# A change to a kernel

A Trainium2 kernel in Tile. Each change is traced through the code before it is run; then its result is given, and at the end why.

## The inputs

From the reference program:

~~~python
D_MODEL = 1024
BATCH = 1
SEQ = 4096
DEPTH = 1
DEC_BATCH = 1
DEC_SEQ = 1024
PAST_LEN = 128
N_MEM = 256
HEAD_DIM = 64
D_HY = 384
N_ATT_HEADS = 6
D_ATT = N_ATT_HEADS * HEAD_DIM
N_MEM_HEADS = 4
D_MEM = N_MEM_HEADS * HEAD_DIM
D_MIX = D_HY + D_ATT + D_MEM
D_IN = 3 * D_HY + 3 * D_ATT + D_MEM + D_MIX
FILTER_BANDS = 16
FILTER_EMB = 1 + 2 * FILTER_BANDS
FILTER_HIDDEN = 64
DECAY_TARGET = 1e-2
FAST_DECAY_PCT = 0.3
SLOW_DECAY_PCT = 1.5
DILATED_CONFIGS = ((128, 1), (512, 4), (2048, 16))
N_BUCKETS = 32
MAX_DISTANCE = 1024
RMS_EPS = 1e-6
NEG_INF = -1e30
kernel_name = 'hymba_hyena_dilated_memxattn_encoder'
_drawn_inputs = setup_inputs
def setup_inputs(seed: int = 0) -> dict:
    key = jax.random.key(seed)
    ks = jax.random.split(key, 24)
    f32 = jnp.float32
    nrm = lambda k, shape, s: jax.random.normal(k, shape, f32) * s
    gain = lambda k, shape: 1.0 + 0.02 * jax.random.normal(k, shape, f32)
    return {
        'x_prompt': jax.random.normal(ks[0], (BATCH, SEQ, D_MODEL), f32),
        'x_sample': jax.random.normal(ks[1], (DEC_BATCH, DEC_SEQ, D_MODEL), f32),
        'mem_prompt': jax.random.normal(ks[2], (BATCH, N_MEM, D_MODEL), f32),
        'mem_sample': jax.random.normal(ks[3], (DEC_BATCH, N_MEM, D_MODEL), f32),
        'norm_in': gain(ks[4], (DEPTH, D_MODEL)),
        'w_in': nrm(ks[5], (DEPTH, D_MODEL, D_IN), D_MODEL ** -0.5),
        'hy_conv_w': nrm(ks[6], (DEPTH, 3, 3 * D_HY), 3 ** -0.5),
        'hy_conv_b': nrm(ks[7], (DEPTH, 3 * D_HY), 0.02),
        'hy_filt_w1': nrm(ks[8], (DEPTH, FILTER_EMB, FILTER_HIDDEN), FILTER_EMB ** -0.5),
        'hy_filt_b1': nrm(ks[9], (DEPTH, FILTER_HIDDEN), 0.02),
        'hy_filt_freq': gain(ks[10], (DEPTH, FILTER_HIDDEN)),
        'hy_filt_w2': nrm(ks[11], (DEPTH, FILTER_HIDDEN, FILTER_HIDDEN), FILTER_HIDDEN ** -0.5),
        'hy_filt_b2': nrm(ks[12], (DEPTH, FILTER_HIDDEN), 0.02),
        'hy_filt_w3': nrm(ks[13], (DEPTH, FILTER_HIDDEN, 2 * D_HY), FILTER_HIDDEN ** -0.5),
        'hy_skip': nrm(ks[14], (DEPTH, D_HY), 1.0),
        'att_q_norm': gain(ks[15], (DEPTH, HEAD_DIM)),
        'att_k_norm': gain(ks[16], (DEPTH, HEAD_DIM)),
        'mem_norm': gain(ks[17], (DEPTH, D_MODEL)),
        'w_mem_kv': nrm(ks[18], (DEPTH, D_MODEL, 2 * D_MEM), D_MODEL ** -0.5),
        'mem_q_norm': gain(ks[19], (DEPTH, HEAD_DIM)),
        'mem_k_norm': gain(ks[20], (DEPTH, HEAD_DIM)),
        'w_out': nrm(ks[21], (DEPTH, D_MIX, D_MODEL), D_MIX ** -0.5),
        'rel_bias': nrm(ks[22], (N_BUCKETS, N_ATT_HEADS), 0.1),
    }
def setup_inputs(seed=0):
    import zlib
    import numpy as np
    out = dict(_drawn_inputs(seed))
    spreads = {}
    factors = {'norm_in': 3.165,
     'hy_conv_b': 3.739,
     'hy_filt_b1': 4.713,
     'hy_filt_freq': 6.913,
     'hy_filt_b2': 4.14,
     'att_q_norm': 49.01,
     'att_k_norm': 38.614,
     'mem_norm': 21.779,
     'mem_q_norm': 22.235,
     'mem_k_norm': 22.53,
     'rel_bias': 64.0}
    for name, (base, spread) in spreads.items():
        noise = np.random.default_rng([zlib.crc32(name.encode()), seed]).standard_normal(out[name].shape)
        drawn = base * np.exp(spread * noise) if base else spread * noise
        out[name] = __import__('jax').numpy.asarray(drawn.astype(out[name].dtype))
    for name, factor in factors.items():
        out[name] = (out[name] * factor).astype(out[name].dtype)
    return out
~~~

## The kernel

This version passes the check below. Parts that the changes do not touch are left out, as marked.

~~~python
import math
from contextlib import ExitStack
import numpy as np
import concourse.bass as bass
import concourse.tile as tile
from concourse import mybir
from concourse._compat import with_exitstack
from concourse.bass_isa import ReduceOp
from concourse.masks import make_identity
F32 = mybir.dt.float32
F32R = mybir.dt.float32r
F16 = mybir.dt.float16
I32 = mybir.dt.int32
AF = mybir.ActivationFunctionType
ALU = mybir.AluOpType
AX = mybir.AxisListType
PSUM = bass.MemoryType.PSUM
DRAM = bass.MemoryType.DRAM
P = 128
DM = 1024
KC = DM // P
DH = 384
H = 6
HM = 4
E = 64
NMEM = 256
EPS = 1e-6
NEG = -1e30
CONFIGS = ((128, 1), (512, 4), (2048, 16))
C_QH, C_QL, C_MQ, C_K = 0, 768, 1152, 1664
ROW = C_K + 768
E1 = E + 1
VH = H * E1
VW = VH + DH
YW = VH + H
N1 = 128
TWO_PI = 2.0 * math.pi
MAGIC = 12582912.0
def _split16(a):
    a = np.asarray(a, np.float64)
    hi = a.astype(np.float16)
    lo = (a - hi.astype(np.float64)).astype(np.float16)
    return hi, lo
def shape_constants(L):
    f32 = np.float32
    N = 2 * L
    NB = N // N1
# ... lines 48 to 59 left out
    def w_of(k1):
        ph = -TWO_PI * ((np.outer(n2, k2) / NB) % 1.0 + ((n2[:, None] * k1) % N) / N)
        return np.cos(ph), np.sin(ph)
    def real_of(k1):
        wr, wi = w_of(k1)
        m = np.block([[wr, wi], [-wi, wr]])
        mx = np.block([[-wi, wr], [-wr, -wi]])
        mi = np.block([[wr.T, -wi.T], [wi.T, wr.T]]) * 0.5
        md = np.block([[wr, wr], [-wi, -wi]]), np.block([[wi, wi], [wr, wr]])
        return m, mx, mi, md
    q = P // (2 * NB)
    G = -(-K1 // q)
    mats = np.zeros((G, P, 3, 2, P), np.float16)
    mdup = np.zeros((G, P, 2, 2, P), np.float16)
    for g in range(G):
        for l in range(q):
            k1 = q * g + l
            if k1 >= K1:
                continue
            s = slice(2 * NB * l, 2 * NB * (l + 1))
            m, mx, mi, md = real_of(k1)
            for j, a in enumerate((m, mx, mi)):
# ... lines 82 to 100 left out
def common_constants():
# ... lines 102 to 114 left out
    c["delta"] = np.ascontiguousarray(np.tile(np.abs(lin)[None, :], (P, 1)))
    rel = np.arange(3 * P) - 191
    one = np.zeros((32, 3, 3 * P), np.float32)
# ... lines 118 to 126 left out
    c["mask"] = np.tile(np.where(np.abs(rel) <= 64, 0.0, NEG).astype(np.float32)[None], (P, 1))
# ... lines 128 to 130 left out
def weave(tc, *streams):
    live = [[g, float(w), 0.0, p] for g, w, p in streams]
    while live:
        s = min(live, key=lambda v: v[2] / v[1])
        tc.cur_priority = s[3]
        try:
            s[2] += next(s[0])
        except StopIteration:
            live.remove(s)
        s[3] = tc.cur_priority
class Layer:
    def __init__(self, ctx, tc, x, out, seqs):
        self.tc, self.nc = tc, tc.nc
        self.x, self.out, self.seqs = x, out, seqs
        self.const = ctx.enter_context(tc.tile_pool(name="const", bufs=1))
        self.dram = ctx.enter_context(tc.tile_pool(name="dram", bufs=1, space=DRAM))
        self.hts, self.rows, self.vrows = {}, {}, {}
        self.yc, self.ym, self.gt = {}, {}, {}
        self.s_d, self.x0_d, self.as_d, self.bs, self.cv = {}, {}, {}, {}, {}
        self.kmT, self.vm, self.rn = {}, {}, {}
    def ld(self, out, in_):
        self.nc.sync.dma_start(out=out, in_=in_)
    def st(self, out, in_):
        self.nc.sync.dma_start(out=out, in_=in_)
    def rsqrt(self, pool, v, n, tag):
        nc = self.nc
        y = pool.tile([P, n], F32, tag=tag + "y", name="rs_y")
        t = pool.tile([P, n], F32, tag=tag + "t", name="rs_t")
        nc.vector.reciprocal(t, v)
        nc.scalar.activation(out=y, in_=t, func=AF.Sqrt)
        nc.vector.tensor_tensor(out=t, in0=y, in1=y, op=ALU.mult)
        nc.vector.scalar_tensor_tensor(out=t, in0=t, scalar=-0.5, in1=v, op0=ALU.mult, op1=ALU.mult)
        nc.vector.scalar_tensor_tensor(out=y, in0=t, scalar=1.5, in1=y, op0=ALU.add, op1=ALU.mult)
        return y
    def pow2(self, out, m):
        self.nc.vector.tensor_single_scalar(
            out=out.bitcast(I32), in_=m.bitcast(I32), scalar=0x7F800000, op=ALU.bitwise_and
        )
    def wsplit(self, pool, parts, S, gain=None, tag="ws", bufs=4):
        nc = self.nc
        n = len(parts)
        ws = []
        a = pool.tile([P, 4, 4], F32, tag=tag + "a", name="wsa", bufs=2)
        for j, (src, _, _) in enumerate(parts):
            w = pool.tile([P, KC, P], F32, tag=tag, name="ws", bufs=bufs)
# ... lines 176 to 195 left out
    def wparts(self, src, cols, dst):
        return [
            (src[:, c:c + P].rearrange("(k p) n -> p k n", p=P), dst[:, :, 0, d * P:(d + 1) * P],
             dst[:, :, 1, d * P:(d + 1) * P])
            for d, c in cols
        ]
    def mm3(self, out, lh, ll, rh, rl, n, pick_l, pick_r, cols=512):
        nc = self.nc
        for k in range(n):
            nc.tensor.matmul(out, pick_l(lh, k), pick_r(rh, k), start=(k == 0), stop=False)
            nc.tensor.matmul(out, pick_l(lh, k), pick_r(rl, k), start=False, stop=False)
            nc.tensor.matmul(out, pick_l(ll, k), pick_r(rh, k), start=False, stop=(k == n - 1))
            yield 3 * 0.425 * cols
    def setup(self):
        nc, c, x = self.nc, self.const, self.x
        self.ident = c.tile([P, P], F32, name="ident")
        make_identity(nc, self.ident)
        self.ident16 = c.tile([P, P], F16, name="ident16")
        nc.vector.tensor_copy(self.ident16, self.ident)
        self.ones = c.tile([P, P], F32, name="ones")
        nc.vector.memset(self.ones, 1.0)
        self.g_in = c.tile([P, KC], F32, name="g_in")
        self.ld(self.g_in, x["norm_in"][0].rearrange("(k p) -> p k", p=P))
        self.g_mem = c.tile([P, KC], F32, name="g_mem")
        self.ld(self.g_mem, x["mem_norm"][0].rearrange("(k p) -> p k", p=P))
        self.S_v = c.tile([P, H], F32, name="S_v")
        self.S_mem = c.tile([P, 4], F32, name="S_mem")
        gains = c.tile([P, 4, E], F32, name="gains")
        for i, nm in enumerate(("att_q_norm", "att_k_norm", "mem_q_norm", "mem_k_norm")):
            self.ld(gains[:, i], x[nm][0].partition_broadcast(P))
        self.gk = c.tile([P, 2, E], F32, name="gk")
        nc.vector.tensor_tensor(out=self.gk, in0=gains[:, 0:4:2], in1=gains[:, 1:4:2], op=ALU.mult)
        a = c.tile([P, 2, 4], F32, name="gsc")
# ... lines 229 to 237 left out
        self.lsc = c.tile([P, 2, 3], F32, name="lsc")
# ... lines 239 to 241 left out
        self.dft = c.tile([P, 4, P], F16, name="dft")
        self.ld(self.dft, x["dft"].rearrange("p (a b) -> p a b", a=4))
        self.cinv, self.mgroups = {}, {}
        for i, (off, L) in enumerate(self.seqs):
            self.cinv[i] = c.tile([P, 2, 64], F16, name=f"cinv{i}")
            self.ld(self.cinv[i], x[f"cinv{i}"].rearrange("p (a b) -> p a b", a=2))
            self.kmT[i] = c.tile([P, 2 * HM, NMEM], F16, name=f"kmT{i}")
            self.vm[i] = c.tile([P, 2, HM * E1 + HM * E], F16, name=f"vm{i}")
            self.rows[i] = self.dram.tile([L, ROW], F16, name=f"rows{i}")
            self.vrows[i] = self.dram.tile([L, VW], F16, name=f"vrows{i}")
            self.s_d[i] = self.dram.tile([3, P, L], F32, name=f"s_d{i}")
            self.x0_d[i] = self.dram.tile([3, P, L], F32, name=f"x0_d{i}")
            self.cv[i] = self.dram.tile([3, P, L], F32, name=f"cv{i}")
            NB = 2 * L // N1
            G = -(-65 // (P // (2 * NB)))
            self.as_d[i] = self.dram.tile([P, NB, 768], F16, name=f"as_d{i}")
            self.as_d[i, "k"] = self.dram.tile([P, NB, 768], F16, name=f"as_k{i}")
            self.bs[i] = self.dram.tile([P, G, 768], F16, name=f"bs{i}")
            self.yc[i] = [self.dram.tile([L, YW], F32, name=f"yc{i}_{j}") for j in range(3)]
            self.ym[i] = self.dram.tile([L, 256], F32, name=f"ym{i}")
            self.gt[i] = [self.dram.tile([P, KC, 512], F32, name=f"gt{i}_{b}") for b in range(L // 512)]
            for b in range(L // P):
                self.hts[i, b] = self.dram.tile([P, 16 * P], F16, name=f"hts{i}_{b}")
    def norm_rows(self, pool, src, bufs=2):
        nc = self.nc
        xt = pool.tile([P, DM], F32, tag="xt", name="xt", bufs=bufs + 1)
        self.ld(xt, src)
        sq = pool.tile([P, DM], F32, tag="sq", name="sq", bufs=1)
        v = pool.tile([P, 1], F32, tag="nv", name="nv", bufs=2)
# ... lines 271 to 273 left out
        xn = pool.tile([P, 2, DM], F16, tag="xn", name="xn", bufs=bufs)
# ... lines 275 to 279 left out
    def prep_tile(self, pool, i, b, hT):
        xn = self.norm_rows(pool, self.x[f"x{i}"][b * P:(b + 1) * P, :])
        self.nc.sync.dma_start_transpose(out=hT, in_=xn.rearrange("p a b -> p (a b)"))
        self.st(self.hts[i, b].rearrange("p (a b) -> p a b", a=16), hT)
    def qkv_weights(self, pool, wpool):
        nc = self.nc
        self.wA = wA = pool.tile([P, KC, 2, 1408], F16, name="wA", bufs=1)
# ... lines 287 to 291 left out
        S = pool.tile([P, 11], F32, name="S_w", bufs=1)
        self.S2 = pool.tile([P, 16], F32, name="S2", bufs=1)
        self.Sr = Sr = pool.tile([P, 16], F32, name="Sr", bufs=1)
# ... lines 295 to 300 left out
    def qkv(self, pool, ps):
        nc = self.nc
        wA, S2, Sr = self.wA, self.S2, self.Sr
        tiles = [(i, b) for i, (off, L) in enumerate(self.seqs) for b in range(L // P)]
        groups = ((0, 384), (384, 256), (640, 384), (1024, 384))
        for n, (i, b) in enumerate(tiles):
            h = pool.tile([P, 16, P], F16, tag="hA", name="hA", bufs=3)
            self.ld(h, self.hts[i, b].rearrange("p (a b) -> p a b", a=16))
            zs = pool.tile([P, 1024], F32, tag="zs", name="zs", bufs=2)
            for c0, w in groups:
                z = ps.tile([P, 512], F32, tag="d", name="z", bufs=3)
# ... lines 312 to 319 left out
            sq = pool.tile([P, 1024], F32, tag="sq", name="sq", bufs=1)
            nc.gpsimd.tensor_tensor(out=sq, in0=zs, in1=zs, op=ALU.mult)
            v = pool.tile([P, 16], F32, tag="hv", name="hv", bufs=2)
# ... lines 323 to 333 left out
            rw = pool.tile([P, ROW], F16, tag="rw", name="rw", bufs=2)
# ... lines 335 to 347 left out
            vr = pool.tile([P, VW], F16, tag="vr", name="vr", bufs=2)
# ... lines 349 to 356 left out
    def memory_kv(self, pool, ps):
        nc, x = self.nc, self.x
        wm = pool.tile([P, KC, 2, 512], F16, name="wm", bufs=1)
        S = self.S_mem
        self.wsplit(pool, self.wparts(x["w_mem_kv"][0], [(j, j * P) for j in range(4)], wm), S, self.g_mem)
        Sr = pool.tile([P, 2, 4], F32, name="Srm", bufs=1)
# ... lines 363 to 365 left out
        self.S_vm = self.const.tile([P, HM], F32, name="S_vm")
        for j in range(2):
            nc.vector.tensor_copy(self.S_vm[:, 2 * j:2 * j + 2], S[:, 2 + j:3 + j].to_broadcast([P, 2]))
        for i in range(len(self.seqs)):
            for b in range(2):
                xn = self.norm_rows(pool, x[f"mem{i}"][b * P:(b + 1) * P, :], 1)
                hT = pool.tile([P, 16, P], F16, tag="hT", name="hT", bufs=1)
                nc.sync.dma_start_transpose(out=hT, in_=xn.rearrange("p a b -> p (a b)"))
                z = ps.tile([P, 512], F32, tag="e", name="z", bufs=2)
                yield from self.mm3(z, 0, 1, 0, 1, KC, lambda a, k: hT[:, KC * a + k, :], lambda a, k: wm[:, k, a, :])
                sq = pool.tile([P, 1024], F32, tag="sq", name="sq", bufs=1)
                nc.scalar.activation(out=sq[:, 0:256], in_=z[:, :256], func=AF.Square)
                v = pool.tile([P, 4], F32, tag="mv", name="mv", bufs=2)
# ... lines 379 to 383 left out
                kn = pool.tile([P, 4, E], F32, tag="kn", name="kn", bufs=1)
# ... lines 385 to 391 left out
                rw = pool.tile([P, 2, HM, 2, E], F16, tag="mrw", name="mrw", bufs=1)
# ... lines 393 to 408 left out
    def bias_tables(self, pool, ps):
        nc, x, c = self.nc, self.x, self.const
        oh = pool.tile([32, 3, 3 * P], F32, name="oh", bufs=1)
        self.ld(oh, x["onehot"].rearrange("p (a b) -> p a b", a=3))
        rb = pool.tile([32, H], F32, name="rb", bufs=1)
        self.ld(rb, x["rel_bias"])
        rbb = pool.tile([32, H, P], F32, name="rbb", bufs=1)
        nc.vector.tensor_copy(rbb, rb.unsqueeze(2).to_broadcast([32, H, P]))
        mask = pool.tile([P, 3 * P], F32, name="mask", bufs=1)
        self.ld(mask, x["mask"])
        self.tab_d = self.dram.tile([18, P * 384], F32, name="tab_d")
        for cf in range(3):
            for h in range(H):
                e = ps.tile([P, 512], F32, tag="e", name="e", bufs=2)
                nc.tensor.matmul(e[:, :384], rbb[:, h, :], oh[:, cf, :], start=True, stop=True)
                t = pool.tile([P, 384], F32, tag="tb", name="tb", bufs=2)
# ... lines 425 to 429 left out
    def hyena_filter(self, pool, ps, psf):
        nc, x = self.nc, self.x
        small = pool.tile([P, 5], F32, name="fsm", bufs=1)
# ... lines 433 to 437 left out
        w1 = pool.tile([66, P], F32, name="fw1", bufs=1)
        w2 = pool.tile([P, P], F32, name="fw2", bufs=1)
# ... lines 440 to 444 left out
        w3 = pool.tile([P, DH], F32, name="fw3", bufs=1)
        for a in range(2):
            self.ld(w3[64 * a:64 * a + 64, :], x["hy_filt_w3"][0][:, a * DH:(a + 1) * DH])
        m = pool.tile([P, 6], F32, name="fm", bufs=1)
# ... lines 449 to 454 left out
        w3s = pool.tile([P, 2, DH], F16, name="fw3s", bufs=1)
# ... lines 456 to 461 left out
        delta = pool.tile([P, DH], F32, name="delta", bufs=1)
# ... lines 463 to 465 left out
    def filter_time(self, pool, psf, small, w1, w2, w3s, delta, m):
        nc, x = self.nc, self.x
        hid = pool.tile([P, max(L for _, L in self.seqs)], F32, name="hid", bufs=1)
        bd = [pool.tile([P, 2, 8, P], F16, name=f"bd{j}", bufs=1) for j in range(2)]
        for j in range(2):
            nc.gpsimd.memset(bd[j], 0.0)
        def sin_layer(dst, src_ps, frb):
            a = pool.tile([P, 512], F32, tag="fa", name="fa", bufs=1)
            r = pool.tile([P, 512], F32, tag="fr", name="fr", bufs=1)
# ... lines 475 to 487 left out
        for i, (off, L) in enumerate(self.seqs):
            NB = 2 * L // N1
            for t0 in range(0, L, 512):
                ft = pool.tile([66, 512], F32, tag="ft", name="ft", bufs=1)
                self.ld(ft, x[f"feats{i}"][:, t0:t0 + 512])
                p1 = psf.tile([P, 512], F32, tag="e", name="p1", bufs=2)
                nc.tensor.matmul(p1, w1, ft, start=True, stop=True)
                yield 860
                h1 = pool.tile([P, 512], F32, tag="h1", name="h1", bufs=1)
                sin_layer(h1, p1, small[:, 3:4])
                p2 = psf.tile([P, 512], F32, tag="e", name="p2", bufs=2)
# ... lines 499 to 501 left out
            tneg = pool.tile([P, 2], F32, tag="tneg", name="tneg", bufs=1)
            self.ld(tneg, x[f"tneg{i}"])
            dec = pool.tile([P, DH], F32, tag="dec", name="dec", bufs=1)
            nc.scalar.activation(out=dec, in_=delta, func=AF.Exp, scale=tneg[:, 0:1])
            step = pool.tile([P, DH], F32, tag="step", name="step", bufs=1)
            nc.scalar.activation(out=step, in_=delta, func=AF.Exp, scale=tneg[:, 1:2])
            ksum = pool.tile([P, DH], F32, tag="ksum", name="ksum", bufs=1)
            hv = hid[:, :L].rearrange("p (n t) -> p t n", t=NB)
            for n0 in range(0, NB, 8):
                b = bd[(n0 // 8) % 2]
                for a in range(2):
                    rs = slice(64 * a, 64 * a + 64)
                    nc.scalar.activation(out=b[rs, 0, :, rs], in_=hv[rs, n0:n0 + 8, :], func=AF.Copy)
                    nc.gpsimd.tensor_tensor(
# ... lines 516 to 524 left out
                for n4 in range(n0, n0 + 8, 4):
                    av = pool.tile([P, 4, 2, DH], F16, tag="fav", name="fav", bufs=2)
                    for n2 in range(n4, n4 + 4):
                        f = psf.tile([P, 512], F32, tag="e", name="f", bufs=2)
# ... lines 529 to 533 left out
                        kt = pool.tile([P, DH], F32, tag="kt", name="kt", bufs=2)
                        nc.vector.tensor_tensor(out=kt, in0=f[:, :DH], in1=dec, op=ALU.mult)
                        nc.gpsimd.tensor_tensor(out=dec, in0=dec, in1=step, op=ALU.mult)
                        ks = pool.tile([P, 2, DH], F16, tag="ks", name="ks", bufs=2)
# ... lines 538 to 544 left out
                        a1 = psf.tile([P, 512], F32, tag="f", name="a1", bufs=2)
# ... lines 546 to 554 left out
            kn = psf.tile([P, 512], F32, tag="e", name="kn", bufs=2)
            nc.tensor.matmul(kn[:, :DH], self.ones, ksum, start=True, stop=True)
            yield 650
            v = pool.tile([P, DH], F32, tag="kv", name="kv", bufs=1)
            nc.vector.tensor_scalar(out=v, in0=kn[:, :DH], scalar1=m[:, 4:5], scalar2=None, op0=ALU.add)
            self.rn[i] = self.const.tile([P, DH], F32, name=f"rn{i}")
            nc.vector.tensor_scalar_mul(self.rn[i], self.rsqrt(pool, v, DH, "kr"), 128.0 / 16.0)
    def groups_of(self, i):
        NB = 2 * self.seqs[i][1] // N1
        return NB, P // (2 * NB)
    def load_stage(self, pool, i, src, g0, n, tag, nb, bufs=2):
        nc = self.nc
        NB, q = self.groups_of(i)
        if q == 1:
            t = pool.tile([P, nb, 768], F16, tag=tag, name=tag, bufs=bufs)
# ... lines 570 to 573 left out
        t = pool.tile([P, 17, 768], F16, tag=tag + "s", name=tag + "s", bufs=1)
        nc.vector.memset(t[:, 16, :], 0.0)
        nc.vector.memset(t[0:32, 0, :], 0.0)
        for l in range(q):
            n = len(range(l, 65, q))
            self.ld(t[32 * l:32 * l + 16, 0:n], src[l:65:q].rearrange("k n c -> n k c"))
            k0 = 1 if l == 0 else 0
            self.ld(t[32 * l + 16:32 * l + 32, k0:16], src[64 + l + q * k0:128:q].rearrange("k n c -> n k c"))
        return t
    def batches(self, i, nb):
        NB, q = self.groups_of(i)
        if q > 1:
            return [(g, 1) for g in range(17)]
        return [(0, 1)] + [(g, min(nb, 64 - g)) for g in range(1, 64, nb)] + [(64, 1)]
    def hyena_weights(self, pool, wpool):
        nc, x = self.nc, self.x
        wh = pool.tile([P, KC, 2, 1152], F16, name="wh", bufs=1)
        cw = pool.tile([P, 9, 3], F32, name="cw", bufs=1)
        for j in range(3):
            self.ld(cw[:, :, j], x["hy_conv_w"][0][j].rearrange("(c p) -> p c", p=P))
        cb = pool.tile([P, 9], F32, name="cb", bufs=1)
        self.ld(cb, x["hy_conv_b"][0].rearrange("(c p) -> p c", p=P))
        for js in ((0, 3, 6), (1, 4, 7), (2, 5, 8)):
            sh = pool.tile([P, 3], F32, name=f"Sh{js[0]}", bufs=1)
# ... lines 598 to 601 left out
    def hyena_proj(self, pool, ps):
        nc = self.nc
        wh, cw, cb = self.hy
        tail = pool.tile([P, 9, 2], F32, name="tail", bufs=1)
        self.smax = {}
        blocks = [(i, b) for i, (off, L) in enumerate(self.seqs) for b in range(L // 512)]
        def load(n):
            i, b = blocks[n]
            hT = pool.tile([P, 4, 16, P], F16, tag="hB", name="hB", bufs=2)
            for t in range(4):
                self.prep_tile(pool, i, 4 * b + t, hT[:, t])
            return hT
        nxt = load(0)
        for n, (i, b) in enumerate(blocks):
            L = self.seqs[i][1]
            nb = L // 512
            if b == 0:
                self.smax[i] = self.const.tile([P, 3, nb], F32, name=f"smax{i}")
            hT = nxt
            if n + 1 < len(blocks):
                nxt = load(n + 1)
            first, last = b == 0, b == nb - 1
# ... lines 624 to 626 left out
            for c in range(3):
                us = []
                for g in range(3):
                    j = 3 * g + c
                    z = ps.tile([P, 512], F32, tag="d", name="zh", bufs=3)
# ... lines 632 to 636 left out
                    zb = pool.tile([P, 516], F32, tag="zb", name="zb", bufs=2)
# ... lines 638 to 646 left out
                    u = pool.tile([P, 514], F32, tag=f"u{g}", name="u", bufs=1)
# ... lines 648 to 682 left out
    def load_group(self, pool, g):
# ... lines 684 to 688 left out
        kT = pool.tile([P, 6, 384], F16, tag="kT", name="kT", bufs=2)
        qT = pool.tile([P, 9, 256], F16, tag="qT", name="qT", bufs=2)
        v = pool.tile([P, 3, VW], F16, tag="v", name="v", bufs=2)
        if g["pair"]:
            for a in range(2):
                nc.sync.dma_start_transpose(out=kT[:, :, 64 * a:64 * a + 64], in_=rows[r + a, :, C_K:ROW])
                nc.sync.dma_start_transpose(out=qT[:, :, 64 * a:64 * a + 64], in_=rows[r + a, :, C_QH:C_MQ])
                self.ld(v[64 * a:64 * a + 64, 0, :], vr[r + a])
            g["chunks"] = {0: 0}
        else:
            nc.sync.dma_start_transpose(out=kT[:, :, :nk], in_=rows[r, g["k0"]:g["k1"], C_K:ROW])
            nc.sync.dma_start_transpose(
                out=qT[:, :, :g["nq"]], in_=rows[r, g["q0"]:g["q0"] + g["nq"], C_QH:C_MQ]
            )
            cuts = [g["k0"]] + list(range(g["q0"] + 64, g["k1"], 128))
            ends = cuts[1:] + [g["k1"]]
            g["chunks"] = {s: j for j, s in enumerate(cuts)}
            full = [j for j, (s, e) in enumerate(zip(cuts, ends)) if e - s == 128]
            part = [j for j, (s, e) in enumerate(zip(cuts, ends)) if e - s != 128]
            if full:
                f0, nf = full[0], len(full)
                assert full == list(range(f0, f0 + nf))
                self.ld(
                    v[:, f0:f0 + nf, :],
                    vr[r, cuts[f0]:cuts[f0] + 128 * nf].rearrange("(j p) c -> p j c", p=P),
                )
            for j in part:
                self.ld(v[:ends[j] - cuts[j], j, :], vr[r, cuts[j]:ends[j]])
        g["kT"], g["qT"], g["v"] = kT, qT, v
    def attention(self, pool, ps):
        nc = self.nc
# ... lines 720 to 722 left out
        tiles = [(gi, t) for gi, g in enumerate(groups) for t in range(g["nq"] // P)]
        state = {}
        def scores(n):
            gi, t = tiles[n]
            g = groups[gi]
            if t == 0 and gi + 1 < len(groups):
                self.load_group(pool, groups[gi + 1])
            q0 = g["q0"] + t * P
            if g["pair"]:
                ks, ke, tb, t0 = 0, 128, self.tabp, 0
                chunks = [(0, 128, 0)]
            else:
                ks, ke = max(0, q0 - 64), min(g["n"], q0 + 192)
                tb, t0 = tab[g["cf"]], ks - (q0 - 64)
                chunks = [(ks - ks, q0 + 64 - ks, g["chunks"][ks]), (q0 + 64 - ks, ke - ks, g["chunks"][q0 + 64])]
            W = ke - ks
            kc = ks - g["k0"]
            pt = pool.tile([P, H, 256], F32, tag="pt", name="pt", bufs=4)
            y = pool.tile([P, YW], F32, tag="y", name="y", bufs=4)
            mx = pool.tile([P, H], F32, tag="mx", name="mx", bufs=4)
            for pr in range(3):
                s = ps.tile([P, 2, 256], F32, tag="e", name="s", bufs=2)
                for a in range(2):
                    h = 2 * pr + a
                    nc.tensor.matmul(
                        s[:, a, :W], g["qT"][:, h, t * P:(t + 1) * P], g["kT"][:, h, kc:kc + W],
                        start=True, stop=False,
                    )
                    lr = slice(64 * a, 64 * a + 64)
                    nc.tensor.matmul(
                        s[:, a, :W], g["qT"][lr, 6 + pr, t * P:(t + 1) * P], g["kT"][lr, h, kc:kc + W],
                        start=False, stop=True,
                    )
                    nc.vector.tensor_tensor_reduce(
                        out=pt[:, h, :W], in0=s[:, a, :W], in1=tb[:, h, t0:t0 + W], scale=self.lsc[:, 0, 0:1],
                        scalar=-3.0e38, op0=ALU.add, op1=ALU.max, accum_out=mx[:, h:h + 1],
                    )
                yield 4 * 110
            nc.vector.tensor_scalar_mul(y[:, VH:YW], mx, -1.0)
            for h in range(H):
                nc.scalar.activation(
                    out=pt[:, h, :W], in_=pt[:, h, :W], func=AF.Exp, bias=y[:, VH + h:VH + h + 1],
                )
            state[n] = (g, q0, chunks, pt, y, W)
        def finish(n):
            g, q0, chunks, pt, y, W = state.pop(n)
            yp = ps.tile([P, 512], F32, tag="g", name="yp", bufs=1)
            res = []
            def tp(pr):
                tt = ps.tile([P, 2, 2, P], F32, tag="f", name="tt", bufs=2)
                for ci, (a0, a1, vj) in enumerate(chunks):
                    for a in range(2):
                        nc.tensor.transpose(tt[:a1 - a0, a, ci, :], pt[:, 2 * pr + a, a0:a1], self.ident)
                th = pool.tile([P, 2, 2, P], F16, tag="th", name="th", bufs=3)
                tl = pool.tile([P, 2, 2, P], F16, tag="tl", name="tl", bufs=3)
                if len(chunks) == 2 and all(a1 - a0 == P for a0, a1, _ in chunks):
                    nc.scalar.activation(out=th, in_=tt, func=AF.Copy)
                    nc.vector.tensor_tensor(out=tl, in0=tt, in1=th, op=ALU.subtract)
                else:
                    for ci, (a0, a1, vj) in enumerate(chunks):
                        k = a1 - a0
                        nc.scalar.activation(out=th[:k, :, ci, :], in_=tt[:k, :, ci, :], func=AF.Copy)
                        nc.vector.tensor_tensor(
                            out=tl[:k, :, ci, :], in0=tt[:k, :, ci, :], in1=th[:k, :, ci, :], op=ALU.subtract
                        )
                return th, tl
            def pv(pr, th, tl):
                for a in range(2):
                    h = 2 * pr + a
                    last = len(chunks) - 1
                    for ci, (a0, a1, vj) in enumerate(chunks):
                        k = a1 - a0
                        o = yp[:, h * E1:(h + 1) * E1]
                        vh = g["v"][:k, vj, h * E1:(h + 1) * E1]
                        vl = g["v"][:k, vj, VH + h * E:VH + (h + 1) * E]
                        nc.tensor.matmul(o, th[:k, a, ci, :], vh, start=(ci == 0), stop=False)
                        nc.tensor.matmul(o[:, :E], th[:k, a, ci, :], vl, start=False, stop=False)
                        nc.tensor.matmul(o, tl[:k, a, ci, :], vh, start=False, stop=(ci == last))
            for pr in range(3):
                res.append(tp(pr))
                yield 430
                if pr:
                    pv(pr - 1, *res[pr - 1])
                    yield 320
            yield 0
            pv(2, *res[2])
            yield 320
            nc.scalar.activation(out=y[:, :VH], in_=yp[:, :VH], func=AF.Copy)
            dst = self.yc[g["seq"]][g["cf"]].rearrange("(n d) c -> d n c", d=g["dil"])
            if g["pair"]:
                for a in range(2):
                    self.st(dst[g["r"] + a], y[64 * a:64 * a + 64])
            else:
                self.st(dst[g["r"], q0:q0 + P], y)
        LAG = 2
        fin = {}
        for n in range(len(tiles) + LAG + 1):
            s = scores(n) if n < len(tiles) else iter(())
            m = n - LAG
            if 0 <= m < len(tiles):
                fin[m] = finish(m)
            f = fin.get(m, iter(()))
            o = fin.pop(m - 1, iter(()))
            for part in ((s, 1), (f, 1), (o, 2), (s, 1), (f, 2), (s, 2), (f, 3)):
                for _ in range(part[1]):
                    try:
                        yield next(part[0])
                    except StopIteration:
                        break
    def mem_attention(self, pool, ps):
        nc = self.nc
        for i, (off, L) in enumerate(self.seqs):
            km, vm = self.kmT[i], self.vm[i]
            for b in range(L // 256):
                qT = pool.tile([P, 9, 256], F16, tag="qT", name="qT", bufs=2)
                nc.sync.dma_start_transpose(out=qT[:, 0:4], in_=self.rows[i][b * 256:(b + 1) * 256, C_MQ:C_K])
                for t in range(2):
                    pt = pool.tile([P, H, 256], F32, tag="pt", name="pt", bufs=4)
                    y = pool.tile([P, YW], F32, tag="y", name="y", bufs=4)
                    mx = pool.tile([P, H], F32, tag="mx", name="mx", bufs=4)
                    sm = pool.tile([P, H], F32, tag="sm", name="sm", bufs=3)
                    for pr in range(2):
                        s = ps.tile([P, 2, 256], F32, tag="e", name="s", bufs=2)
                        for a in range(2):
                            h = 2 * pr + a
                            for half in range(2):
                                nc.tensor.matmul(
                                    s[:, a, :], qT[:, h, t * P:(t + 1) * P], km[:, 4 * half + h, :],
                                    start=(half == 0), stop=(half == 1),
                                )
                        nc.vector.tensor_reduce(out=mx[:, 2 * pr:2 * pr + 2], in_=s, axis=AX.X, op=ALU.max)
                        nc.vector.tensor_scalar_mul(
                            mx[:, 2 * pr:2 * pr + 2], mx[:, 2 * pr:2 * pr + 2], self.lsc[:, 1, 2:3]
                        )
                        for a in range(2):
                            h = 2 * pr + a
                            nc.scalar.activation(
                                out=pt[:, h, :], in_=s[:, a, :], func=AF.Exp, bias=mx[:, h:h + 1],
# ... lines 861 to 863 left out
                    yp = ps.tile([P, 512], F32, tag="g", name="yp", bufs=1)
                    for pr in range(2):
                        tt = ps.tile([P, 2, 2, P], F32, tag="f", name="tt", bufs=2)
                        for a in range(2):
                            for ci in range(2):
                                nc.tensor.transpose(
                                    tt[:, a, ci, :], pt[:, 2 * pr + a, ci * P:(ci + 1) * P], self.ident
                                )
                        th = pool.tile([P, 2, 2, P], F16, tag="th", name="th", bufs=3)
                        tl = pool.tile([P, 2, 2, P], F16, tag="tl", name="tl", bufs=3)
# ... lines 874 to 876 left out
                        for a in range(2):
                            h = 2 * pr + a
                            o = yp[:, h * E1:(h + 1) * E1]
                            for ci in range(2):
# ... lines 881 to 896 left out
    def gate_weights(self, pool, wpool):
        nc, x = self.nc, self.x
        wg = pool.tile([P, KC, 2, 1024], F16, name="wg", bufs=1)
        Sg = pool.tile([P, 8], F32, name="Sg", bufs=1)
        for j0 in (0, 4):
            self.wsplit(
                wpool, self.wparts(x["w_in"][0], [(j, 2560 + j * P) for j in range(j0, j0 + 4)], wg),
                Sg[:, j0:j0 + 4], self.g_in,
            )
        self.gw = wg, Sg
    def gates(self, pool, ps):
# ... lines 908 to 910 left out
        def load(n):
            i, b = blocks[n]
            hT = pool.tile([P, 4, 16, P], F16, tag="hB", name="hB", bufs=2)
            for t in range(4):
                self.ld(hT[:, t], self.hts[i, 4 * b + t].rearrange("p (a b) -> p a b", a=16))
            return hT
        nxt = load(0)
        for n, (i, b) in enumerate(blocks):
            hT = nxt
            if n + 1 < len(blocks):
                nxt = load(n + 1)
            for j in range(8):
                z = ps.tile([P, 512], F32, tag="d", name="zg", bufs=3)
# ... lines 924 to 928 left out
                o = pool.tile([P, 512], F32, tag="go", name="go", bufs=3)
                nc.scalar.activation(out=o, in_=z, func=AF.Identity, scale=Sg[:, j:j + 1])
                self.st(self.gt[i][b][:, j, :], o)
    def long_conv(self, pool, ps, i):
        nc, x = self.nc, self.x
        L = self.seqs[i][1]
        NB, q = self.groups_of(i)
        nb = L // 512
        m = pool.tile([P, 3, 4], F32, tag="lm", name="lm", bufs=1)
# ... lines 938 to 943 left out
        with self.pool("pc1") as sub:
            s16 = sub.tile([P, 3, 2 * L], F16, name="s16", bufs=1)
            for t0 in range(0, L, 1024):
                for c in range(3):
                    sv = s16[:, c].rearrange("p (a l) -> p a l", a=2)
                    t = sub.tile([P, 1024], F32, tag="sl", name="sl", bufs=2)
# ... lines 950 to 959 left out
        with self.pool("pc3") as sub:
            big = sub.tile([P, 3, L], F32, name="big", bufs=1)
            yield from self.conv_stage3(sub, ps, i, big, m)
    def conv_stage1(self, pool, ps, i, s16):
        nc = self.nc
        L = self.seqs[i][1]
        NB, q = self.groups_of(i)
        views = [s16[:, c, :2 * L].rearrange("p (n t) -> p t n", t=NB) for c in range(3)]
        for n0 in range(0, NB, 4):
            av = pool.tile([P, 4, 2, DH], F16, tag="av", name="av", bufs=2)
            for n2 in range(n0, n0 + 4):
                tp = ps.tile([P, 1024], F16, tag="g", name="tp", bufs=1)
# ... lines 972 to 974 left out
                ts = pool.tile([P, DH], F16, tag="ts", name="ts", bufs=3)
                nc.vector.tensor_copy(ts, tp[:, :DH])
                a1 = ps.tile([P, 512], F32, tag="e", name="a1", bufs=2)
# ... lines 978 to 985 left out
    def conv_stage2(self, pool, ps, i):
        nc, x = self.nc, self.x
        NB, q = self.groups_of(i)
        PASSES = ((0, 0), (0, 1), (1, 0))
        if q > 1:
            AK = self.load_stage(pool, i, self.as_d[i, "k"], 0, 17, "fk2", 17)
            A = self.load_stage(pool, i, self.as_d[i], 0, 17, "fa2", 17)
        for g0, n in self.batches(i, 4):
            ag = g0
            if q == 1:
                AK = self.load_stage(pool, i, self.as_d[i, "k"], g0, n, "fk2", 4)
                A = self.load_stage(pool, i, self.as_d[i], g0, n, "fa2", 4)
                ag = 0
            kr = slice(0, 64) if (q == 1 and g0 in (0, 64)) else slice(0, P)
            mt = pool.tile([P, 4, 3, 2, P], F16, tag="mt", name="mt", bufs=2)
            self.ld(mt[:, :n], x[f"mats{i}"][g0:g0 + n].rearrange("g p (m a b) -> p g m a b", m=3, a=2))
            if q > 1:
                md = pool.tile([P, 4, P], F16, tag="md", name="md", bufs=2)
                self.ld(md, x[f"mdup{i}"][g0].rearrange("p (a b) -> p a b", a=4))
            bo = pool.tile([P, 4, 2, DH], F16, tag="bo", name="bo", bufs=2)
            for j in range(n):
                kt = pool.tile([P, 2, DH], F32, tag="kt", name="kt", bufs=2)
                for v in range(1 if q == 1 else 2):
                    kp = ps.tile([P, 512], F32, tag="e", name="kp", bufs=2)
# ... lines 1010 to 1024 left out
                for v in range(2):
                    xp = ps.tile([P, 512], F32, tag="f", name="xp", bufs=2)
# ... lines 1027 to 1032 left out
                    p = pool.tile([P, DH], F32, tag=f"p{v}", name="p", bufs=2)
# ... lines 1034 to 1037 left out
                yy = pool.tile([P, 2, DH], F16, tag="yy", name="yy", bufs=2)
                nc.scalar.activation(out=yy[:, 0], in_=t[0], func=AF.Copy)
                nc.gpsimd.tensor_tensor(out=yy[:, 1], in0=t[0], in1=yy[:, 0], op=ALU.subtract)
                bp = ps.tile([P, 512], F32, tag="e", name="bp", bufs=2)
# ... lines 1042 to 1049 left out
    def conv_stage3(self, pool, ps, i, out, m):
        nc = self.nc
        L = self.seqs[i][1]
# ... lines 1053 to 1055 left out
        for n0 in range(0, NB, nbat):
            bt = pool.tile([P, nbat, 768], F16, tag="bt", name="bt", bufs=2)
# ... lines 1058 to 1069 left out
            for c in range(3):
                o = ps.tile([P, nbat, 64], F32, tag="f", name="o", bufs=2)
# ... lines 1072 to 1083 left out
    def out_weights(self, pool, wpool):
        nc, x = self.nc, self.x
        self.wo = wo = pool.tile([P, KC, 2, DM], F32R, name="wo", bufs=1)
        for k in range(KC):
            w = wpool.tile([P, DM], F32, tag="wos", name="wos", bufs=2)
            self.ld(w, x["w_out"][0][k * P:(k + 1) * P, :])
            nc.scalar.activation(out=wo[:, k, 0], in_=w, func=AF.Copy)
            nc.vector.tensor_tensor(out=wo[:, k, 1], in0=w, in1=wo[:, k, 0].bitcast(F32), op=ALU.subtract)
    def output(self, pool, ps):
        nc, x, wo = self.nc, self.x, self.wo
        skip = pool.tile([P, 3], F32, name="skip", bufs=1)
        self.ld(skip, x["hy_skip"][0].rearrange("(c p) -> p c", p=P))
        B = 256
        blocks = [(i, b) for i, (off, L) in enumerate(self.seqs) for b in range(L // B)]
        def hy(n):
            i, b = blocks[n]
            sl = slice(b * B, (b + 1) * B)
            ld3 = []
            for nm, d in (("hc", self.cv[i]), ("hs", self.s_d[i]), ("hx", self.x0_d[i])):
                t = pool.tile([P, 3, B], F32, tag=nm, name=nm, bufs=2)
                self.ld(t, d[:, :, sl].rearrange("c p l -> p c l"))
                ld3.append(t)
            g = pool.tile([P, KC, B], F32, tag="gg", name="gg", bufs=2)
# ... lines 1107 to 1115 left out
            mx = pool.tile([P, 3, B], F32, tag="mxh", name="mxh", bufs=2)
            nc.gpsimd.tensor_tensor(out=mx, in0=cvt, in1=g[:, 0:3], op=ALU.mult)
            return g, mx
        def merge(n, t):
            i, b = blocks[n]
            t0 = b * B + t * P
            y3 = pool.tile([P, 3, YW], F32, tag="y3", name="y3", bufs=2)
            for j in range(3):
                self.ld(y3[:, j], self.yc[i][j][t0:t0 + P])
            ya = pool.tile([P, 640], F32, tag="ya", name="ya", bufs=2)
            self.ld(ya[:, DH:640], self.ym[i][t0:t0 + P])
            xr = pool.tile([P, DM], F32, tag="xr", name="xr", bufs=2)
            self.ld(xr, x[f"x{i}"][t0:t0 + P, :])
            w = pool.tile([P, 3, H], F32, tag="mw", name="mw", bufs=2)
            d = pool.tile([P, 3, H], F32, tag="md", name="md", bufs=2)
# ... lines 1131 to 1158 left out
            return ya, xr
        todo = [(n, t) for n in range(len(blocks)) for t in range(B // P)]
        pend = {0: hy(0)}
        ms = {0: merge(0, 0), 1: merge(0, 1)}
        def mixed(k):
            n, t = todo[k]
            g, mxh = pend[n]
            ya, xr = ms.pop(k)
            ts = slice(t * P, (t + 1) * P)
            hi = pool.tile([P, KC, P], F32R, tag="mhi", name="mhi", bufs=2)
            lo = pool.tile([P, KC, P], F32R, tag="mlo", name="mlo", bufs=2)
            mm = pool.tile([P, 5, P], F32, tag="mm", name="mm", bufs=2)
            for c0, nchunk in ((0, 4), (4, 1)):
                tp = ps.tile([P, 4, P], F32, tag="f", name="ot", bufs=2)
# ... lines 1173 to 1183 left out
        for k, (n, t) in enumerate(todo):
            i, b = blocks[n]
            if t == 0 and n + 1 < len(blocks):
                pend[n + 1] = hy(n + 1)
            if k + 2 < len(todo):
                ms[k + 2] = merge(*todo[k + 2])
            hi, lo, xr = cur
            if k + 1 < len(todo):
                cur = mixed(k + 1)
            if t == B // P - 1:
                pend.pop(n)
            for hf in range(2):
                o = ps.tile([P, 512], F32, tag="d", name="oo", bufs=3)
# ... lines 1197 to 1205 left out
    def load_tables(self, pool):
        nc = self.nc
        self.tab = []
        for cf in range(3):
            t = pool.tile([P, H, 256], F32, name=f"tab{cf}", bufs=1)
# ... lines 1211 to 1216 left out
        bm = pool.tile([P, P], F32, name="bm", bufs=1)
        self.ld(bm, self.x["bmask"])
        self.tabp = pool.tile([P, H, P], F32, name="tabp", bufs=1)
# ... lines 1220 to 1222 left out
    def pool(self, name, space=None, side=None):
        kw = {"space": space} if space is not None else {}
        return self.tc.tile_pool(name=name, bufs=1, side=side, reuse_waits="tile", **kw)
    def run(self):
# ... lines 1227 to 1229 left out
        with self.pool("ps", PSUM) as ps:
# ... lines 1231 to 1233 left out
                def side():
                    with self.pool("p1f", side="right") as sub:
                        yield from self.hyena_filter(sub, ps, ps)
                    with self.pool("p1b", side="right") as sub:
                        yield from self.bias_tables(sub, ps)
                    with self.pool("p1m", side="right") as sub:
                        yield from self.memory_kv(sub, ps)
                weave(tc, (self.hyena_proj(pool, ps), 466, 2 * step), (side(), 170, step))
            tc.cur_priority = 3 * step
            with self.pool("p2", side="right") as pool:
                with self.pool("p2w", side="right") as wpool:
                    self.qkv_weights(pool, wpool)
                def fft():
                    for i in range(len(self.seqs)):
                        with self.pool("pc0") as sub:
                            yield from self.long_conv(sub, ps, i)
# ... lines 1250 to 1257 left out
                    def att():
                        yield from self.attention(pool, ps)
                        yield from self.mem_attention(pool, ps)
# ... lines 1261 to 1270 left out
def tile_layer(ctx: ExitStack, tc: tile.TileContext, x, out, seqs):
    Layer(ctx, tc, x, out, seqs).run()
_SEQS = ((0, 4096), (4096, 1024))
_PARAMS = [
# ... lines 1275 to 1278 left out
def device_inputs(inputs, seqs, xs, mems):
    arrays = {n: np.ascontiguousarray(inputs[n]) for n in _PARAMS}
    arrays.update(common_constants())
    for i, (off, L) in enumerate(seqs):
        arrays[f"x{i}"] = np.ascontiguousarray(np.asarray(inputs[xs[i]]).reshape(L, DM))
        arrays[f"mem{i}"] = np.ascontiguousarray(np.asarray(inputs[mems[i]]).reshape(NMEM, DM))
        for k, v in shape_constants(L).items():
            arrays[f"{k}{i}"] = v
    return {k: np.ascontiguousarray(v) for k, v in arrays.items()}
def kernel(**inputs):
# ... lines 1289 to 1294 left out
    for name, a in arrays.items():
        feed[f"in_{name}"] = a
        aps[name] = nc.dram_tensor(f"in_{name}", a.shape, mybir.dt.from_np(a.dtype), kind="ExternalInput").ap()
    outs = [nc.dram_tensor(f"out_{i}", (L, DM), F32, kind="ExternalOutput").ap() for i, (_, L) in enumerate(seqs)]
# ... lines 1299 to 1305 left out
~~~

## The check

Each version is built for the chip and then run in the instruction-level simulator with its race detector on. The run must end, and the outputs must be finite and agree with the reference within bounds. A version can fail by a data race, a semaphore race, a deadlock, NaN or inf, wrong values, a read of memory that it has not written, or a refusal by the build. The simulator fills memory that was never written with NaN and refuses most reads of bytes that still belong to an earlier tile. Tile gives a tile its slot at its first write; tiles of one tag take their slots in the order in which the code first writes them, while other ready work may be reordered; a deadlock over slots is found when the kernel is built. The race detector takes semaphore waits and drains, with what follows from them, as order. Queue order serves between TensorE's matmuls and transposes, except in the row-tile case below; on another engine it does not order a compute instruction's write after an earlier compute instruction's read, whatever the distance. It also counts as data races, when nothing orders them, two engines on one PSUM bank and 32-partition quadrant, reads included; two matmuls from different row tiles of one tiling mode into one bank and quadrant; and two Pool instructions in which different Q7 cores both read or both write the same 16 partitions, the cores being counted from each operand's start partition. A wait on an engine's compute instruction covers its earlier compute instructions. Most reads of SBUF or PSUM bytes last written under another tensor's name are refused, padding included.

## Change 1, to the kernel above

~~~diff
--- before.py
+++ after.py
@@ -753,6 +753,8 @@
                         s[:, a, :W], g["qT"][lr, 6 + pr, t * P:(t + 1) * P], g["kT"][lr, h, kc:kc + W],
                         start=False, stop=True,
                     )
+                for a in range(2):
+                    h = 2 * pr + a
                     nc.vector.tensor_tensor_reduce(
                         out=pt[:, h, :W], in0=s[:, a, :W], in1=tb[:, h, t0:t0 + W], scale=self.lsc[:, 0, 0:1],
                         scalar=-3.0e38, op0=ALU.add, op1=ALU.max, accum_out=mx[:, h:h + 1],
~~~

### Trace

1. The diff has one hunk, in `scores`. It splits the `for a in range(2)` loop in two. For each `pr`, all four matmuls into PSUM tile `s` (tag "e", [P, 2, 256] F32, bufs=2) now come first. The two `tensor_tensor_reduce` calls follow; they read `s[:, a, :W]` and `tb`, and write `pt[:, h, :W]` and `mx[:, h:h+1]`. No tile, shape, tag or instruction is added or removed.

2. Indices. The second loop recomputes `h = 2 * pr + a`: pr=0 gives 0, 1; pr=1 gives 2, 3; pr=2 gives 4, 5. `lr` is used only in the first loop, and `W`, `t0`, `tb` are set before the `pr` loop. The later `for h in range(H)` rebinds `h`. Each reduce keeps its operands.

3. Bank. `s` holds 2 × 256 × 4 = 2048 bytes per partition, one bank. a=0 takes columns 0..W-1 and a=1 takes columns 256..256+W-1. All four outputs cover 128 partitions, so all four quadrants.

4. New order on TensorE for pr=0:
- M1: `qT[:, 0]`, `kT[:, 0]`, 128 rows, `start=True`, into s[:,0].
- M2: `lr` = 0:64, `qT[0:64, 6]`, `kT[0:64, 0]`, `start=False`, into s[:,0].
- M3: 128 rows, `start=True`, into s[:,1].
- M4: `lr` = 64:128, `qT[64:128, 6]`, `kT[64:128, 1]`, `start=False`, into s[:,1].

5. Do the written-bits spoil head 0? The Trainium skill, "PSUM — Partial Sum Buffer", states that a first matmul clears bits over the bank and leaves the data. M1 clears the bits and writes columns 0..W-1, and M2 adds onto them. M3 clears the bank's bits again, after the a=0 group has ended; no later matmul adds into columns 0..255. M4 adds where M3 set bits. The same page says matmuls start and complete in program order. The reduce for h=0 therefore reads M1+M2, and the one for h=1 reads M3+M4.

6. Which waits went away? In the old order the reduce of a=0 read the bank between M2 and M3. Tile serializes two engines on one bank within a tile, so the chain was M2 → reduce(a=0) → M3 → M4, with semaphore waits at the first two arrows. That put M2 before M4 by waits. In the new order nothing from another engine touches `s` between M1 and M4.

7. Are M2 and M4 different row tiles? The Trainium skill, "TensorE: Matmul & The Clock Gate", states that the row position comes from where the operands start in SBUF. M2 contracts 64 rows from partition 0, and M4 contracts 64 rows from partition 64. Both have 128 output partitions, so they share one tiling mode and differ in row tile. By step 3 they write one bank and all four quadrants. The PSUM page says different row tiles must not access a bank at once, and that a different address within the bank and quadrant still collides.

8. Does anything still order them? M3 lies between them, a full-array matmul. On the chip it may keep the two apart in time. The check, however, takes only waits and drains as order across row tiles and excludes queue order there. Tile gives two TensorE instructions in one PSUM tile queue order only. A wait carried by M3 or M4 would have to follow from M2's completion. Their inputs `qT` and `kT` come from the `dma_start_transpose` calls in `load_group`, issued a group ahead, which do not follow from M2. The slot wait for `s` falls on M1, the first write. The `yield 4 * 110` comes after both loops, so `weave` places no foreign instruction among M1..M4 in program order. The printed lines leave the pair M2, M4 unordered.

9. Trips. First non-pair tile, q0=0: ks=0, ke=192, W=192, so M2 writes columns 0..191 and M4 columns 256..447. Middle tile: W=256, columns 0..255 and 256..511. Pair tile: W=128. `lr` does not depend on W, so the pair recurs for every `pr` of every tile. The group list in `attention` is left out and does not change this.

10. Remaining places. Both reduces now follow the four matmuls and wait for M4 through the bank tracking, so no TensorE write meets a VectorE read. They write disjoint `h` slices of `pt` and `mx`. Across `pr`, M4 of one trip and M2 of the next use different tiles, either in different banks or separated by the release wait. First writes of "e", "pt" and "mx" keep their order within each tag, and `s` is released after its second reduce as before, so no slot cycle forms.

11. Weighing. Values, indices, space and slots hold. The one fault is the loss of the wait chain between M2 (rows 0:64) and M4 (rows 64:128) on one bank. It is present on every schedule from the first `scores` call. The doubt is whether the detector counts the full-array M3 as separating them; the stated rule does not. A PSUM bank race is the forecast.

Verdict before the run: it fails with a data race (chance of passing: 33 in 100).

### Result

The version failed with a data race.

~~~text
PsumBankConflict: PSUM bank conflict (core 0): PE WRITE(s_16906) and the earlier PE WRITE(s_16906) both use PSUM bank 3, partitions 0-31, and nothing orders them: the earlier instruction is PE instruction #17506 and engine PE is only synchronized with PE instructions through #17358. PSUM collision: two Tensor Engine matmuls from different row tiles (stationary operands at SBUF partitions 0 and 64, tiling mode 64x128) write the same PSUM bank quadrant (partitions 0-127 and 0-127) without ordering. The PE array runs different row tiles of one tiling mode concurrently; on trn2 this is NRT error 1004 (PSUM_COLLISION) at 4 or more fp32 columns per matmul and silently wrong sums at 1-2 columns.
Prior Instruction I-16908 :  PE Matmult out=[dt.float32@s_16906_set:[[512, 128], [1, 192]]] in=[dt.float16@kT_16890_set:[[2304, 64], [1, 192]], dt.float16@qT_16891_set+1536:[[2304, 64], [1, 128]]] start_tensor_calc=False stop_tensor_calc=True tile_size=(64, 128) tile_position=(0, 0) ldweights=False 
Current Instruction I-16910 :  PE Matmult out=[dt.float32@s_16906_set+256:[[512, 128], [1, 192]]] in=[dt.float16@kT_16890_set+147840:[[2304, 64], [1, 192]], dt.float16@qT_16891_set+148992:[[2304, 64], [1, 128]]] start_tensor_calc=False stop_tensor_calc=True tile_size=(64, 128) tile_position=(64, 0) ldweights=False  update:S[PE_49]+=4
~~~

## Trying a fix

Steps 6 to 8 found this fault: I-16908 is M2, tile_position (0, 0), and I-16910 is M4, (64, 0), both 64x128, both writing s_16906 in bank 3 over partitions 0-127. PE is synchronized only through #17358, short of #17506. Each row tile needs its own bank.

~~~diff
--- before.py
+++ after.py
@@ -742,14 +742,14 @@
             mx = pool.tile([P, H], F32, tag="mx", name="mx", bufs=4)
             for pr in range(3):
-                s = ps.tile([P, 2, 256], F32, tag="e", name="s", bufs=2)
+                s = [ps.tile([P, 512], F32, tag="e", name="s", bufs=2) for _ in range(2)]
                 for a in range(2):
                     h = 2 * pr + a
                     nc.tensor.matmul(
-                        s[:, a, :W], g["qT"][:, h, t * P:(t + 1) * P], g["kT"][:, h, kc:kc + W],
+                        s[a][:, :W], g["qT"][:, h, t * P:(t + 1) * P], g["kT"][:, h, kc:kc + W],
                         start=True, stop=False,
                     )
                     lr = slice(64 * a, 64 * a + 64)
                     nc.tensor.matmul(
-                        s[:, a, :W], g["qT"][lr, 6 + pr, t * P:(t + 1) * P], g["kT"][lr, h, kc:kc + W],
+                        s[a][:, :W], g["qT"][lr, 6 + pr, t * P:(t + 1) * P], g["kT"][lr, h, kc:kc + W],
                         start=False, stop=True,
                     )
@@ -757,5 +757,5 @@
                     h = 2 * pr + a
                     nc.vector.tensor_tensor_reduce(
-                        out=pt[:, h, :W], in0=s[:, a, :W], in1=tb[:, h, t0:t0 + W], scale=self.lsc[:, 0, 0:1],
+                        out=pt[:, h, :W], in0=s[a][:, :W], in1=tb[:, h, t0:t0 + W], scale=self.lsc[:, 0, 0:1],
                         scalar=-3.0e38, op0=ALU.add, op1=ALU.max, accum_out=mx[:, h:h + 1],
                     )
~~~

M2 and M4 now write different banks, and a slot's reuse waits for the reduce that waited for its matmuls. Tag "e" keeps two slots of one bank, so the PSUM total is unchanged. The new risk is slots: both may be wanted while another stream holds one. Each s tile is released by its own reduce, which needs no later tile of "e", so no cycle should form. The left-out users of "e" leave a small doubt. Chance of passing: 87 in 100.

The patched version passed the check.

The run confirms that one bank per head cures the fault: in program order all four matmuls still come before the two reduces. M3 is now the first write of its own tile and may carry a slot wait, but M2 and M4 need no order while their tiles lie in different banks, and if M3 took the first tile's slot it would wait for that tile's reduce. A separate bank is one cure; the try's sentence that each row tile needs its own bank is too strict, since a wait between M2 and M4 would also serve. The patched version was not run on a chip. It gives up an overlap: a `pr` trip now takes both "e" slots, so the next trip's first matmul waits for this trip's first reduce. That no slot cycle forms is borne out by the build.

## Why change 1 failed

The rule stands in the Trainium skill, "PSUM — Partial Sum Buffer": matmuls from different row tiles of one tiling mode must not write one bank and quadrant unsynchronized. Before the change, the `tensor_tensor_reduce` of a=0 read the bank between the two, so TensorE waited on VectorE, which had waited on the first.

The skill page measured error 1004 for such writes at 4 or more columns; whether the intervening matmul separates this pair on a chip is not run.

The trace in hindsight. Steps 6 to 8 decided it and hold. The message confirms step 9's first trip, W=192 with M4 starting at column 256. It also settles the doubt of step 11: the detector does not count the full-array M3 as order.

To carry over. When a VectorE or ScalarE access to a PSUM tile is moved out from between matmuls, list the matmuls that write one bank and quadrant there, with their operand start partitions and row counts. If two of one tiling mode start at different partitions, look for a semaphore wait between them or a separate PSUM tile per row tile.
